# A change to a kernel

A Trainium2 kernel in raw Bass. Each change is traced through the code before it is run; then its result is given, and at the end why.

## The inputs

From the reference program:

~~~python
D_MODEL = 1024
BATCH = 1
SEQ = 256
DEPTH = 2
N_A = DEPTH // 2
N_B = DEPTH - N_A
CONV_W = 3
N_HEADS = 8
HEAD_DIM = D_MODEL // N_HEADS
BLOCK = 256
TOPK = 3
Q_CHUNK = 32
ROT_DIM = HEAD_DIM // 4
ROPE_THETA = 500000.0
MEM_LEN = 256
MEM_HEADS = 4
MEM_HEAD_DIM = D_MODEL // MEM_HEADS
D_FF = ((8 * D_MODEL + 3 * 256 - 1) // (3 * 256)) * 256
EPS = 1e-6
DEPTH_2 = 1
DN_HEADS = 8
DN_HEAD_DIM = 128
DN_WIDTH = DN_HEADS * DN_HEAD_DIM
CONV_K = 5
CHUNK = 64
MLA_HEADS = 8
Q_LORA = 512
KV_LORA = 256
NOPE_DIM = 128
ROPE_DIM = 64
V_DIM = 128
QK_DIM = NOPE_DIM + ROPE_DIM
MLA_WIDTH = MLA_HEADS * V_DIM
ROPE_THETA_2 = 10000.0
Q_BLOCK = 128
N_EXPERTS = 16
CAPACITY_FACTOR = 2
D_EXPERT = 1024
N_BRANCHES = 2
N_MOD = 6
IN_SPLITS = (3 * DN_WIDTH,
             DN_WIDTH,
             2 * DN_HEADS,
             2 * DN_HEADS,
             Q_LORA,
             KV_LORA,
             ROPE_DIM,
             N_BRANCHES * D_MODEL)
N_IN = sum(IN_SPLITS)
def setup_inputs(seed=0):
    out = dict(first_inputs(seed))
    for name, value in second_inputs(seed + 1).items():
        if name != "x":
            out[name + "_2"] = value
    return out
def setup_inputs(seed=0):
    import zlib
    import numpy as np
    out = dict(_drawn_inputs(seed))
    spreads = {}
    factors = {'norm_mem': 8.0,
     'norm_memkv': 8.0,
     'norm_ffn': 3.278,
     'norm_final': 2.714,
     'kv_norm': 8.0,
     'b_mod_2': 4.165,
     'g_mix_2': 5.612,
     'a_log_2': 2.745,
     'dn_o_gain_2': 8.0,
     'q_gain_2': 8.0,
     'w_uq_2': 3.131,
     'kv_gain_2': 8.0,
     'g_ffn_2': 5.005}
    for name, (base, spread) in spreads.items():
        noise = np.random.default_rng([zlib.crc32(name.encode()), seed]).standard_normal(out[name].shape)
        drawn = base * np.exp(spread * noise) if base else spread * noise
        out[name] = __import__('jax').numpy.asarray(drawn.astype(out[name].dtype))
    for name, factor in factors.items():
        out[name] = (out[name] * factor).astype(out[name].dtype)
    return out
~~~

## The kernel

This version passes the check below. Parts that the changes do not touch are left out, as marked.

~~~python
import math
import concourse.bass as bass
import numpy as np
from concourse import mybir
ALU = mybir.AluOpType
ACT = mybir.ActivationFunctionType
F32 = mybir.dt.float32
F32R = mybir.dt.float32r
I32 = mybir.dt.int32
AX_X = mybir.AxisListType.X
P = 128
EPS = 1e-6
# ... lines 13 to 16 left out
BANK = 512
SEQ = 256
D = 1024
KT = D // P
TT = SEQ // P
D_FF = 2816
FT = D_FF // P
ROT = 32
# ... lines 25 to 29 left out
ROPE_2 = 64
# ... lines 31 to 33 left out
TWO_PI = 2.0 * math.pi
# ... lines 35 to 37 left out
ROUND = 1.5 * 2.0**23
class Queue:
    def __init__(self, sem, chain):
        self.sem, self.n, self.ops = sem, 0, []
        self.chain, self.links = chain, 0
    def do(self, fn, *after):
        self.n += 1
        def run(e):
            for sem, value in after:
                e.wait_ge(sem, value)
            fn(e).then_inc(self.sem, 1)
        self.ops.append(run)
        return (self.sem, self.n)
    def raw(self, fn):
        self.ops.append(fn)
class Chain:
    def __init__(self, e, sem, base):
        self.e, self.sem, self.base, self.k = e, sem, base, 0
    def link(self, ins):
        self.k += 1
        ins.then_inc(self.sem, 1)
        self.e.wait_ge(self.sem, self.base + self.k)
def build(nc, A, out, debug=None):
    sbuf_at = {}
    top = [0]
    def place(name, shape, dt, offset=None):
        size = 4 * int(np.prod(shape[1:]))
        if offset is None:
            offset = top[0]
            top[0] += (size + 31) // 32 * 32
        sbuf_at[name] = offset
        return nc.alloc_sbuf_tensor_at(name, list(shape), dt, offset=BASE + offset)
    BASE = (nc.sbuf_base + 63) // 64 * 64
    S = {n: nc.alloc_semaphore(n) for n in (
        "pe_done", "act_done", "dve_done", "pool_done", "sp_done",
        "pe_chain", "act_chain", "dve_chain", "pool_chain",
        "hi_ready", "lo_ready", "chunk_used", "act_evac", "dve_evac")}
# ... lines 75 to 82 left out
    bank = [nc.alloc_psum_tensor(f"bank{b}", [P, BANK], F32) for b in range(8)]
    G = bank[:4]
    X = bank[4:]
# ... lines 86 to 89 left out
    h_hi = place("h_hi", [P, KT, SEQ], F32R)
    h_lo = place("h_lo", [P, KT, SEQ], F32R)
    xn = place("xn", [P, TT, D], F32)
    ident = place("ident", [P, P], F32)
    ones = place("ones", [P, P], F32)
    vcol = place("vcol", [P, 256], F32)
    small = place("small", [P, 192], F32)
    neg_half = place("neg_half", [P, 8], F32)
    swap1 = place("swap1", [ROT, ROT], F32)
    swap2 = place("swap2", [ROPE_2, ROPE_2], F32)
    rope1 = place("rope1", [ROT, 2, SEQ], F32)
    rope2 = place("rope2", [ROPE_2, 2, SEQ], F32)
    a_hi = place("a_hi", [P, FT, SEQ], F32R)
    a_lo = place("a_lo", [P, FT, SEQ], F32R)
    invf = place("invf", [ROPE_2, 2], F32)
    F0 = top[0]
    class Stream:
# ... lines 107 to 113 stand in the diff
        return (S["chunk_used"], RING + st.n)
    def act_evacs():
        return (S["act_evac"], st.evac_a)
    def dve_evacs():
        return (S["dve_evac"], st.evac_v)
    def finish(result=None):
        stored = nc.alloc_semaphore("stored")
        waits = [all_used(), dve_evacs(), act_evacs(), (S["dve_done"], dve.n), (S["pool_done"], pool.n)]
        if debug is not None:
            load_chunks(AHEAD, cols(A["conv_w_in"][0]), st.n)
        def store(e):
            for w in waits:
                e.wait_ge(*w)
            e.dma_start(out[0].rearrange("(t p) d -> p t d", p=P), (x if result is None else result)[:, :, :]).then_inc(stored, 16)
# ... lines 128 to 149 left out
        (dst, src), = parts
        h = dst.shape[1] // 2
        return [(dst[:, 0:h, :], src[:, 0:h, :]), (dst[:, h:2 * h, :], src[:, h:2 * h, :])]
    def load_chunks(n, source, base):
        def run(e):
            def one(c, u):
# ... lines 156 to 158 left out
                for dst, src in halves(source(c, raw[slot])):
                    e.dma_start(dst, src).then_inc(raw_in[slot], 16)
# ... lines 161 to 163 left out
    def hi_split(e, m, slot):
        e.wait_ge(raw_in[slot], (m - slot) * (LANDED // RING) + LANDED)
        e.wait_ge(S["chunk_used"], m + 1)
        e.activation(whi[slot][:, :], raw[slot][:, :], ACT.Copy).then_inc(S["hi_ready"], 1)
    def lo_split(e, m, slot):
        e.wait_ge(S["hi_ready"], m + 1)
        e.wait_ge(S["chunk_used"], m + 1)
        e.tensor_tensor(wlo[slot][:, :], raw[slot][:, :], whi[slot][:, :].bitcast(F32),
                        ALU.subtract).then_inc(S["lo_ready"], 1)
    def first_splits():
        for m in range(AHEAD):
            act.raw(lambda e, m=m: hi_split(e, m, m % RING))
            dve.raw(lambda e, m=m: lo_split(e, m, m % RING))
    def gemm(n, source, pe_chunk, act_chunk=None, dve_chunk=None, ready=(), act_ready=(),
             dve_ready=(), last=False, act_links=0, dve_links=0, pe_free=None, evac_every=True):
# ... lines 179 to 191 stand in the diff
                    if dve_chunk is not None:
                        e.wait_ge(S["dve_evac"], ev + c - 3)
                    else:
                        e.wait_ge(S["act_evac"], ea + c - 3)
# ... lines 196 to 204 left out
        def runner(split, chunk, waits, sem, evbase, links, chain):
            def run(e):
                def one(c, u):
                    splits(e, c, u, split, 0)
                    if chunk is not None:
                        if isinstance(c, int) and c == 0:
                            for s_, v_ in waits:
                                e.wait_ge(s_, v_)
                        e.wait_ge(S["chunk_used"], RING + base + c + 1)
                        ch = Chain(e, chain[0], chain[1] + c * links)
                        chunk(e, c, u, ch).then_inc(sem, 1)
                        assert ch.k == links, (ch.k, links)
                if chunk is not None:
                    for s_, v_ in waits:
                        e.wait_ge(s_, v_)
# ... lines 220 to 225 left out
        act.links += act_links * n
        dve.links += dve_links * n
        if act_chunk is not None:
            st.evac_a += n
# ... lines 230 to 235 stand in the diff
        k = K // P
        def source(c, slot):
            return [(slot[:, 0:k * width].rearrange("p (k n) -> p k n", k=k),
                     v[:, :, bass.ds(c * width + first, width)])]
        return source
    def chain_sources(*pairs):
        def source(c, slot):
            for n_, s_ in pairs:
                if c < n_:
                    return s_(c, slot)
                c -= n_
        return source
    def fm_chunk(bh, bl, width=256, kts=KT):
        def chunk(e, c, u, slot):
# ... lines 250 to 255 stand in the diff
                    ins = e.matmul(dst, wlo[slot][:, lo:hi_], bh[:, k, :], start=False,
                                   stop=(k == kts - 1))
            return ins
        return chunk
    def tm_chunk(bh, bl, width=256, kts=KT):
        def chunk(e, c, u, slot):
# ... lines 262 to 267 stand in the diff
                    e.matmul(dst, bh[:, k, xs], w1, start=False, stop=False)
                    ins = e.matmul(dst, bl[:, k, xs], w0, start=False, stop=(k == kts - 1))
            return ins
        return chunk
# ... lines 272 to 274 left out
    def copy_tm(dst, width=256):
# ... lines 276 to 278 left out
    def add_tm(dst, width=256):
        def chunk(e, c, u, ch):
            d = dst[:, :, bass.ds(c * width, width)]
            return e.tensor_tensor(d, d, G[u][:, :].rearrange("p (t n) -> p t n", t=TT), ALU.add)
        return chunk
# ... lines 284 to 286 left out
    vat, r = {}, 0
    for n_, k_ in VROWS:
        vat[n_] = r
        r += k_
    V1 = r
    vrow = place("vrow", [P, 2, P], F32, offset=sbuf_at["xn"])
    n_misc = 0
    def col(name, k=0):
        return vcol[:, vat[name] + k:vat[name] + k + 1]
# ... lines 296 to 304 stand in the diff
    def load_vectors(e):
        for n_, k_ in VROWS:
            src = A[n_]
            flat = src.rearrange(" ".join("abc"[:len(src.shape)]) + " -> (" + " ".join("abc"[:len(src.shape)]) + ")")
            e.dma_start(vrow[vat[n_]:vat[n_] + k_, 0, :], flat.rearrange("(k p) -> k p", p=P)).then_inc(misc, 16)
        w5 = A["conv_w_2"][0].rearrange("w (k p) -> (w k) p", p=P)
        e.dma_start(vrow[0:CONV2 * 24, 1, :], w5).then_inc(misc, 16)
        e.dma_start(invf[:, :], A["inv_freq"]).then_inc(pos_in, 16)
        for j, nm in enumerate(("positions", "positions_2")):
            e.dma_start(pos_i[:, j, :], A[nm].broadcast_to((ROPE_2, SEQ))).then_inc(pos_in, 16)
# ... lines 315 to 321 left out
    t_id = pool.do(lambda e: e.affine_select(out=ident[:, :], in_=ident[:, :], compare_op=ALU.not_equal,
                                             fill=1.0, base=0, pattern=[[-1, P]], channel_multiplier=1), t)
    for sw, n_ in ((swap1, ROT), (swap2, ROPE_2)):
# ... lines 325 to 330 left out
    t_swap = t
    act.raw(lambda e: e.wait_ge(*t_nh))
    for n_ in range(4):
        act.raw(lambda e, n_=n_: e.activation(small[:, 160 + n_:161 + n_], neg_half[:, 0:1], ACT.Copy).then_inc(S["act_evac"], 1))
        act.raw(lambda e, n_=n_: e.activation(small[:, 164 + n_:165 + n_], neg_half[:, 0:1], ACT.Copy).then_inc(S["chunk_used"], 1))
        dve.raw(lambda e, n_=n_: e.memset(small[:, 168 + n_:169 + n_], 0.0).then_inc(S["dve_evac"], 1))
        dve.raw(lambda e, n_=n_: e.memset(small[:, 172 + n_:173 + n_], 0.0).then_inc(S["lo_ready"], 1))
    first_splits()
    pe.do(lambda e: e.transpose(X[0][:, 0:V1], vrow[0:V1, 0, :], ident[0:V1, 0:V1]), MISC, t_id)
    t = pe.do(lambda e: e.transpose(X[0][:, 128:128 + 120], vrow[0:120, 1, :], ident[0:120, 0:120]))
    dve.do(lambda e: e.tensor_copy(vcol[:, 0:V1], X[0][:, 0:V1]), t)
    t_vcol = dve.do(lambda e: e.tensor_copy(vcol[:, 128:248], X[0][:, 128:248]))
# ... lines 343 to 364 stand in the diff
        slot_of["n"] += 1
        ss, rs = small[:, s0:s0 + 2], small[:, s0 + 2:s0 + 4]
        a_ = dve.do(lambda e: e.tensor_tensor_reduce(
            out=xn[:, 0, 0:width], in0=src[:, 0, :], in1=src[:, 0, :], scale=1.0, scalar=0.0,
            op0=ALU.mult, op1=ALU.add, accum_out=ss[:, 0:1]), *ready)
        b_ = act.do(lambda e: e.activation(xn[:, 1, 0:width], src[:, 1, :], ACT.Square,
                                           accum_out=ss[:, 1:2]), *ready)
# ... lines 372 to 406 stand in the diff
        def scores(h):
            b = h % 2
            w = list(ready) + ([xfree[b]] if xfree[b] else []) + ([t_soft[h - 2]] if h >= 2 else [])
# ... lines 410 to 414 left out
        def softmax(h, ts):
# ... lines 416 to 421 left out
            if causal is not None:
                tm = dve.do(lambda e: e.tensor_tensor(p3[:, :, :], s3, causal[:, :, :], ALU.add), ts, *wfree, *ready)
                src = p3[:, :, :]
                soft_free = tm
            else:
                tm = ts
                src = s3
            t = dve.do(lambda e: e.tensor_reduce(mx, src, AX_X, ALU.max), tm)
            t = dve.do(lambda e: e.tensor_scalar(nb, mx, -scale, None, ALU.mult), t)
            for t_ in range(TT):
                te = act.do(lambda e, t_=t_: e.activation(
# ... lines 433 to 455 left out
        def values(h, tc):
# ... lines 457 to 466 left out
            th = act.do(lambda e: e.activation(a_hi[:, h * kts:(h + 1) * kts, :], o3, ACT.Copy), tok, *free)
            tl = dve.do(lambda e: e.tensor_tensor(a_lo[:, h * kts:(h + 1) * kts, :], o3,
                                                  a_hi[:, h * kts:(h + 1) * kts, :].bitcast(F32),
# ... lines 470 to 475 stand in the diff
        for h in range(heads):
            if h + 1 < heads:
                ts = scores(h + 1)
            tc = turn(h, tp)
# ... lines 480 to 485 stand in the diff
    qT = place("qT", [P, KT, SEQ], F32, offset=F0)
    kT = place("kT", [P, KT, SEQ], F32, offset=F0 + 8192)
    vv = place("vv", [P, TT, D], F32, offset=F0 + 16384)
    mem = place("mem", [P, TT, D], F32, offset=F0 + 24640)
# ... lines 490 to 492 left out
    ht_f = place("ht_f", [P, 2, 2, SEQ], F32, offset=F0 + 38976)
    bc_flat = place("bc_flat", [P, 2 * KT * SEQ], F32, offset=F0)
# ... lines 495 to 501 left out
    mem_in = nc.alloc_semaphore("mem_in")
    def load_mem(e):
        e.dma_start(mem[:, :, :], A["mem"][0].rearrange("(t p) d -> p t d", p=P)).then_inc(mem_in, 16)
    act.raw(load_mem)
    t = pool.do(lambda e: e.memset(causal[:, :, :], 0.0))
    for t_ in range(TT):
# ... lines 508 to 510 left out
    t_causal = t
    def flat(v):
        return v
    th = norm_to_features(x, [(x_in, 16)], lambda k: col("norm_mix", k), None, [])
# ... lines 515 to 522 stand in the diff
        ch.link(e.tensor_tensor(z2, G[u][:, :].rearrange("p (k t) -> p k t", k=2), cT[:, k0:k0 + 2, :], ALU.mult))
        for k in (k0, k0 + 1):
            y = cT[:, k, :]
            for w in range(CONV1):
# ... lines 527 to 529 left out
                else:
                    ch.link(e.scalar_tensor_tensor(out=y, in0=zT[:, k, w:w + SEQ], scalar=wc, in1=y,
                                                   op0=ALU.mult, op1=ALU.add))
        y2 = cT[:, k0:k0 + 2, :]
        ch.link(e.tensor_tensor(y2, y2, bT[:, k0:k0 + 2, :], ALU.mult))
# ... lines 535 to 544 stand in the diff
        gemm(4, cols(W, first=D), tm_chunk(h_hi, h_lo), act_chunk=copy_tm(vv))
        tx = norm_to_features(x, [x_ready], lambda k: col("norm_mem", 8 * l + k), None, [all_used()])
        gemm(4, cols(A["mem_w_q"][l]), fm_chunk(h_hi, h_lo), act_chunk=copy_fm(qT), ready=[tx])
        def score(e, h, t_, dst):
            for k in (2 * h, 2 * h + 1):
                ins = e.matmul(dst, qT[:, k, t_ * P:(t_ + 1) * P], kT[:, k, :], start=(k == 2 * h), stop=(k == 2 * h + 1))
            return ins
        to = attention(4, 2, 256 ** -0.5, score, vv, (pb0, pb1), ptb, [act_evacs(), dve_evacs()], free=[all_used()])
        gemm(4, cols(A["mem_w_o"][l]), tm_chunk(a_hi, a_lo), dve_chunk=add_tm(x), ready=[to], last=last)
    def ffn(l, last=False):
        tx = norm_to_features(x, [dve_evacs()], lambda k: col("norm_ffn", 8 * l + k), None, [all_used()])
# ... lines 556 to 571 left out
        gemm(FT, source, fm_chunk(h_hi, h_lo), act_chunk=act_silu, dve_chunk=dve_gate, dve_links=2,
             ready=[tx], act_ready=[tx], dve_ready=[tx])
# ... lines 574 to 579 left out
        for t_ in range(TT):
            for hf in range(2):
                b = 2 * t_ + hf
                xs = x[:, t_, hf * BANK:(hf + 1) * BANK]
                tok = dve.do(lambda e, b=b, xs=xs: e.tensor_tensor(xs, xs, G[b][:, :], ALU.add), all_used())
# ... lines 585 to 600 left out
        gemm_straight(n, source, chunk, last=last)
    def gemm_straight(n, source, chunk, ready=(), last=False):
# ... lines 603 to 605 left out
        def run_pe(e):
            for sem, value in ready:
                e.wait_ge(sem, value)
# ... lines 609 to 622 left out
    def rope_fm(buf, tiles, tab, swap, rows, ready, tmp):
        n = (tiles + 1) // 2
        f = buf[0:rows, :, :].rearrange("p k t -> p (k t)")
        tf = tmp[0:rows, :, :].rearrange("p k t -> p (k t)")
        for j in range(n):
            kk = min(2, tiles - 2 * j)
            w = list(ready) + ([xfree[j % 4]] if xfree[j % 4] else [])
            cs = slice(j * BANK, j * BANK + kk * SEQ)
            tp = pe.do(lambda e, j=j, cs=cs, kk=kk: e.matmul(X[j % 4][0:rows, 0:kk * SEQ], swap[:, :], f[:, cs],
                                                             start=True, stop=True), *w, t_swap)
            td = dve.do(lambda e, j=j, cs=cs, kk=kk: e.tensor_tensor(
                tf[:, cs].rearrange("p (k t) -> p k t", k=kk),
                X[j % 4][0:rows, 0:kk * SEQ].rearrange("p (k t) -> p k t", k=kk),
                tab[:, 1:2, :].broadcast_to((rows, kk, SEQ)), ALU.mult), tp, t_rope, *ready)
            xfree[j % 4] = td
# ... lines 638 to 644 stand in the diff
    if debug == "ffn0":
# ... lines 646 to 662 stand in the diff
    A0 = sbuf_at["a_hi"]
    XN = sbuf_at["xn"]
    H_IN, DN_W = 4, DN_H * P
    C_Z, C_B, C_CQ, C_CKV, C_KR, C_G = 3072, 4096, 4128, 4640, 4896, 4960
# ... lines 667 to 669 left out
    KEEP = F0 + 43072
    mcol = place("mcol", [P, 4, KT], F32, offset=KEEP)
    dtb = place("dtb", [P, 2, 16], F32, offset=KEEP + 128)
    mod_in, gfin_in = nc.alloc_semaphore("mod_in"), nc.alloc_semaphore("gfin_in")
    def load_late(e):
        for w in (tx, all_used_ffn1):
            e.wait_ge(*w)
        e.dma_start(mod[:, :, :].rearrange("p v d -> p (v d)"),
                    A["b_mod_2"].broadcast_to((P, 6 * D))).then_inc(mod_in, 16)
        e.dma_start(gfin[:, :], A["norm_final"].rearrange("(a d) -> a d", a=1).broadcast_to((P, D))).then_inc(gfin_in, 16)
        for j, nm in enumerate(("a_log_2", "dt_bias_2")):
            e.dma_start(dtb[:, j, :], A[nm].rearrange("a b c -> a (b c)").broadcast_to((P, 16))).then_inc(gfin_in, 16)
# ... lines 682 to 689 left out
    t4 = dve.do(lambda e: e.tensor_tensor(h_lo[:, :, 0:P], cb[:, :, :], h_hi[:, :, 0:P].bitcast(F32), ALU.subtract), t3)
# ... lines 691 to 698 left out
    rs, t = rstd_rows(x, [tx, t4], D, "")
    nfin = []
    for t_ in range(TT):
        nfin.append(dve.do(lambda e, t_=t_, rs=rs: e.scalar_tensor_tensor(
# ... lines 703 to 708 stand in the diff
    t_mod = dve_evacs()
# ... lines 710 to 730 stand in the diff
    vm = place("vm", [P, TT, D], F32, offset=F0 + 24576)
    AU = 14 * SEQ * 4
    lat = place("lat", [P, 6, SEQ], F32, offset=A0 + AU)
    krr = place("krr", [ROPE_2, 1, SEQ], F32, offset=A0 + AU + 6144)
    qr = place("qr", [ROPE_2, 8, SEQ], F32, offset=sbuf_at["a_lo"] + AU)
    ab = place("ab", [P, TT, 32], F32, offset=KEEP + 288)
    gemm(3, cols(Win, first=C_CQ), fm_chunk(h_hi, h_lo), act_chunk=copy_fm(lat[:, :, :]), ready=[th], act_ready=[th])
    def kr_source(c, slot):
        v = Win.rearrange("(k p) n -> p k n", p=P)
        dst = slot[:, 0:KT * 96].rearrange("p (k n) -> p k n", k=KT)
# ... lines 741 to 747 left out
        for t_ in range(TT):
# ... lines 749 to 759 left out
    gemm(1, kr_source, kr_chunk, act_chunk=kr_evac)
# ... lines 761 to 764 left out
    for j, (k0, k1) in enumerate(((0, 4), (4, 6))):
        for k in range(k0, k1):
            tp = pe.do(lambda e, j=j, k=k, k0=k0, k1=k1: e.matmul(X[j][:, 0:SEQ], ones[:, :], sq[:, k, :],
                                                                  start=(k == k0), stop=(k == k1 - 1)), t, xfree[j])
        t2 = dve.do(lambda e, j=j, n_=(k1 - k0) * P: e.tensor_scalar(rl[:, j, :], X[j][:, 0:SEQ], 1.0 / n_, EPS, ALU.mult, ALU.add), tp, th)
        xfree[j] = t2
        t3 = act.do(lambda e, j=j: e.activation(rl[:, j, :], rl[:, j, :], ACT.Sqrt), t2)
        t3 = dve.do(lambda e, j=j: e.reciprocal(rl[:, j, :], rl[:, j, :]), t3)
        for k in range(k0, k1):
            g_ = col("q_gain_2", k) if j == 0 else col("kv_gain_2", k - 4)
            t4 = dve.do(lambda e, j=j, k=k, g_=g_: e.scalar_tensor_tensor(
# ... lines 776 to 778 left out
    def uq_chunk(e, c, u, slot):
# ... lines 780 to 784 left out
        for hh in range(2):
            for (m, o, dst) in ((P, 0, G[u][:, hh * SEQ:(hh + 1) * SEQ]),
                                (64, P, X[c % 2][0:64, hh * SEQ:(hh + 1) * SEQ])):
                for k in range(4):
                    a_ = k * 384 + hh * 192 + o
# ... lines 790 to 810 left out
        for t_ in range(TT):
# ... lines 812 to 827 left out
        xfree[b] = act_evacs()
    t1 = rope_fm(qr, 8, rope2, swap2, ROPE_2, [act_evacs()], xn_rope)
    t1 = rope_fm(krr, 1, rope2, swap2, ROPE_2, [act_evacs(), t1], xn_rope)
# ... lines 831 to 839 left out
    gemm(4, cols(Win, first=C_G + D), tm_chunk(h_hi, h_lo), act_chunk=sig_tm(gat, ACT.Sigmoid), act_ready=[to], ready=[])
# ... lines 841 to 860 left out
    TT_ = place("TT_", [P, TT, NS, CH], F32, offset=A0 + 4096)
# ... lines 862 to 864 left out
    AT = place("AT", [P, TT, NS, CH], F32, offset=A0 + 20480)
# ... lines 866 to 891 left out
        pool.do(lambda e, b=b, cs=cs: e.memset(blk[cs, cs], 1.0), t)
        pool.do(lambda e, b=b, cs=cs: e.memset(hal[cs, b, :], 1.0), t)
        t2 = pool.do(lambda e, b=b, cs=cs: e.memset(tri[cs, :, cs], 1.0), t)
        pool.do(lambda e, cs=cs: e.affine_select(out=id64[cs, :], in_=id64[cs, :], compare_op=ALU.not_equal,
                                                 fill=1.0, base=0, pattern=[[-1, CH]], channel_multiplier=1), t2)
        pool.do(lambda e, cs=cs: e.affine_select(out=tri[cs, 0, cs], in_=tri[cs, 0, cs], compare_op=ALU.is_ge,
                                                 fill=0.0, base=0, pattern=[[1, CH]], channel_multiplier=-1), t2)
        pool.do(lambda e, cs=cs: e.affine_select(out=tri[cs, 1, cs], in_=tri[cs, 1, cs], compare_op=ALU.is_ge,
                                                 fill=0.0, base=0, pattern=[[-1, CH]], channel_multiplier=1), t2)
# ... lines 901 to 922 left out
    t1 = dve.do(lambda e: e.tensor_scalar(s2, s1, -1.0, None, ALU.mult), t)
    t1 = dve.do(lambda e: e.tensor_tensor(s2, s2, s1, ALU.min), t1)
    t1 = act.do(lambda e: e.activation(s2, s2, ACT.Exp), t1)
    t2 = act.do(lambda e: e.activation(dtb[:, 0, :], dtb[:, 0, :], ACT.Exp), (gfin_in, 48))
    t1 = act.do(lambda e: e.activation(s2, s2, ACT.Ln, bias=1.0), t1)
    t1 = dve.do(lambda e: e.scalar_tensor_tensor(out=s1, in0=s1, scalar=0.0, in1=s2, op0=ALU.max, op1=ALU.add), t1, t)
    t1 = dve.do(lambda e: e.scalar_tensor_tensor(out=gg, in0=s1, scalar=-1.0, in1=dtb[:, 0:1, :].broadcast_to((P, TT, 16)),
                                                 op0=ALU.mult, op1=ALU.mult), t1, t2)
    for t_ in range(TT):
# ... lines 932 to 937 left out
        tp = pe.do(lambda e, b=b: e.matmul(X[0][:, 64 + 32 * b:96 + 32 * b], hal[:, b, :], ggf, start=True, stop=True))
    v3 = lambda a_: a_.rearrange("p (t s) -> p t s", t=TT)
    t1 = dve.do(lambda e: e.tensor_copy(gc, v3(X[0][:, 0:32])), tp)
    t2 = dve.do(lambda e: e.tensor_tensor(s1, v3(X[0][:, 32:64]), gc, ALU.subtract), t1)
    t3 = act.do(lambda e: e.activation(glb[:, :, :], X[0][:, 64:128].rearrange("p (b s) -> p b s", b=2), ACT.Exp), tp, t2)
    xfree[0] = t3
    t1 = act.do(lambda e: e.activation(eg, gc, ACT.Exp), t1)
# ... lines 945 to 950 left out
    for grp in range(2):
# ... lines 952 to 982 left out
        gemm(6, conv_source, fm_chunk(h_hi, h_lo), act_chunk=act_pad, dve_chunk=dve_conv, dve_links=9,
             ready=group_free, act_ready=group_free + [tz], dve_ready=[tz])
# ... lines 985 to 998 left out
        for n_, (src, dst) in enumerate(((kf, kt_), (vf, vt_))):
# ... lines 1000 to 1007 left out
        for t_ in range(TT):
# ... lines 1009 to 1015 left out
        for n_, g_ in enumerate((gc, beta)):
            for t_ in range(TT):
                gv = streams(g_, h0)[:, t_, :, :]
                for d_ in range(2):
                    tb_ = dve.do(lambda e, t_=t_, d_=d_, gv=gv: e.tensor_tensor(
# ... lines 1021 to 1027 left out
        for n_, other in enumerate((kf, qf)):
# ... lines 1029 to 1043 left out
        for t_ in range(TT):
# ... lines 1045 to 1056 left out
            tb_ = dve.do(lambda e, t_=t_: e.tensor_tensor(as4(f4(Tm, t_)), as4(f4(Tm, t_)), mk(0), ALU.mult), tb_, t_masks)
            tb_ = dve.do(lambda e, t_=t_: e.tensor_tensor(as4(f4(Tm, t_)), as4(f4(Tm, t_)), g4(t_, 0), ALU.mult), tb_, tqk)
# ... lines 1059 to 1077 left out
        for l in range(1, 6):
# ... lines 1079 to 1098 left out
            for t_ in range(TT):
# ... lines 1100 to 1102 left out
                t_T = dve.do(lambda e, t_=t_: e.tensor_tensor(f4(TT_, t_), f4(TT_, t_), X[t_][:, :].rearrange("p (s j) -> p s j", s=NS), ALU.subtract), tp2)
# ... lines 1104 to 1107 left out
        for step in range(4):
            for d_ in range(2):
# ... lines 1110 to 1162 left out
                if step:
                    t3 = dve.do(lambda e, od=od, w3=w3, d_=d_, b4=b4: e.tensor_tensor(od, w3(G[2 + d_]), b4(eg), ALU.mult), tq, t_tm)
                    t3 = dve.do(lambda e, od=od, w3=w3, d_=d_: e.tensor_tensor(od, od, w3(G[d_]), ALU.add), tin, t3)
# ... lines 1166 to 1169 left out
                else:
                    t3 = pool.do(lambda e, oo=oo, od=od: e.tensor_tensor(oo, oo, od, ALU.add), t3, o_done)
# ... lines 1172 to 1181 left out
    gemm(4, cols(Win, first=C_Z), tm_chunk(h_hi, h_lo), act_chunk=sig_tm(zs, ACT.Silu), ready=t_o, act_ready=t_o)
# ... lines 1183 to 1187 left out
    t = dve.do(lambda e: e.tensor_reduce(rh, osq[:, :, :], AX_X, ALU.add), t)
    t = dve.do(lambda e: e.tensor_scalar(rh, rh, 1.0 / P, EPS, ALU.mult, ALU.add), t)
    t = act.do(lambda e: e.activation(rh, rh, ACT.Sqrt), t)
    t = dve.do(lambda e: e.reciprocal(rh2, rh), t)
# ... lines 1192 to 1197 stand in the diff
                for t_ in range(TT):
                    k = 2 * j + kk
                    tp = pe.do(lambda e, j=j, kk=kk, k=k, t_=t_: e.transpose(
                        X[j][:, kk * SEQ + t_ * P:kk * SEQ + (t_ + 1) * P],
# ... lines 1202 to 1204 left out
            if gain is None:
                th = act.do(lambda e, x3=x3, dsl=dsl: e.activation(a_hi[:, dsl, :], x3, ACT.Copy), tp, *free)
                tl = dve.do(lambda e, x3=x3, dsl=dsl: e.tensor_tensor(a_lo[:, dsl, :], x3, a_hi[:, dsl, :].bitcast(F32), ALU.subtract), th, *free)
            else:
                th = act.do(lambda e, x3=x3, dsl=dsl: e.activation(a_hi[:, dsl, :], x3, ACT.Copy, scale=gain), tp, *free)
                tl = dve.do(lambda e, x3=x3, dsl=dsl: e.scalar_tensor_tensor(
# ... lines 1211 to 1216 stand in the diff
    t_zs_free = t
    gemm(4, cols(Win, first=C_G), tm_chunk(h_hi, h_lo), act_chunk=sig_tm(zs, ACT.Sigmoid), act_ready=[t_zs_free])
    t_gat = act_evacs()
# ... lines 1220 to 1241 left out
    th = norm_to_features(x, [t_x1], lambda k: mcol[:, 3, k:k + 1], lambda k: mcol[:, 2, k:k + 1], [all_used()])
    E, C = N_EXP, CAP
# ... lines 1244 to 1246 left out
    SG = place("SG", [P, TT, E * C], F32, offset=A0 + 4096)
# ... lines 1248 to 1269 left out
                                                        base=b_, pattern=[[-1, C]], channel_multiplier=1), t)
    t_comb = t
    Wr = A["w_router_2"][0].rearrange("(k p) n -> p k n", p=P)
    def r_source(c, slot):
# ... lines 1274 to 1279 stand in the diff
            ins = e.matmul(G[u][0:E, 0:SEQ], w1, h_hi[:, k, :], start=False, stop=(k == KT - 1))
        return ins
    gemm(1, r_source, r_chunk, ready=[th], act_ready=cap_free,
         act_chunk=lambda e, c, u, ch: e.activation(lg[:, :], G[u][0:E, 0:SEQ], ACT.Copy))
    for t_ in range(TT):
        tp = pe.do(lambda e, t_=t_: e.transpose(X[0][:, t_ * E:(t_ + 1) * E], lg[:, t_ * P:(t_ + 1) * P], ident[0:E, 0:E]), act_evacs(), xfree[0])
# ... lines 1286 to 1290 left out
    xfree[0] = t
# ... lines 1292 to 1294 left out
    t_aff = dve.do(lambda e: e.tensor_tensor(a0, a0, col3(sm[:, 2, :]), ALU.mult), t)
    for t_ in range(TT):
        tp = pe.do(lambda e, t_=t_: e.transpose(X[1][0:E, t_ * P:(t_ + 1) * P], a0[:, t_, :], ident[:, :]), t_aff, xfree[1])
    t = dve.do(lambda e: e.tensor_copy(cur[:, 0, :], X[1][0:E, 0:SEQ]), tp, *cap_free)
    xfree[1] = t
    for r_ in range(C // 8):
        a_, b_ = r_ % 2, (r_ + 1) % 2
# ... lines 1302 to 1304 left out
    t1 = dve.do(lambda e: e.memset(lg[:, :], 0.0), act_evacs(), tp)
    t = dve.do(lambda e: e.tensor_tensor_scan(ps[:, :], mk_[:, :], lg[:, :], 0.0, ALU.add, ALU.add), t, t1)
    t = dve.do(lambda e: e.tensor_tensor(ps[:, :], ps[:, :], mk_[:, :], ALU.mult), t)
    for t_ in range(TT):
        tp = pe.do(lambda e, t_=t_: e.transpose(X[0][:, t_ * E:(t_ + 1) * E], ps[:, t_ * P:(t_ + 1) * P], ident[0:E, 0:E]), t, xfree[0])
    t = dve.do(lambda e: e.tensor_copy(a1, l3), tp)
    xfree[0] = t
    e4 = lambda buf, t_: buf[:, t_, :].rearrange("p (e c) -> p e c", e=E)
    for t_ in range(TT):
# ... lines 1314 to 1316 left out
        tb_ = dve.do(lambda e, t_=t_: e.tensor_tensor(
            e4(SG, t_), e4(Sa, t_), a0[:, t_, :].rearrange("p (e a) -> p e a", a=1).broadcast_to((P, E, C)), ALU.mult), ta)
    for k in range(KT):
        b = k % 4
        for t_ in range(TT):
            tp = pe.do(lambda e, b=b, k=k, t_=t_: e.matmul(X[b][:, :], xn[:, t_, k * P:(k + 1) * P], Sa[:, t_, :],
                                                           start=(t_ == 0), stop=(t_ == 1)), ta, tb_, xfree[b])
        xfree[b] = act.do(lambda e, b=b, k=k: e.activation(xeT[:, k, :], X[b][:, :], ACT.Identity,
                                                           bias=mcol[:, 2, k:k + 1], scale=mcol[:, 3, k:k + 1]), tp, *cap_free)
    t_xe = xfree[3]
    for g_ in range(E // 4):
        for t_ in range(TT):
            tp = pe.do(lambda e, g_=g_, t_=t_: e.transpose(X[g_ % 4][:, t_ * P:(t_ + 1) * P], SG[:, t_, g_ * P:(g_ + 1) * P], ident[:, :]), tb_, xfree[g_ % 4])
# ... lines 1330 to 1333 left out
    sx, sgu, scb, shd, sdn, sye = (nc.alloc_semaphore(n_) for n_ in
# ... lines 1335 to 1353 left out
    def sp_experts(e):
        def load(W_, x_, m, j):
            slot = (base + j) % RING
            e.wait_ge(S["lo_ready"], m + j + 1)
            for dst, src in halves([(raw[slot][:, :].rearrange("p (k n) -> p k n", k=KT),
                                     W_[:, bass.ds(x_, 1), :, j * 256:(j + 1) * 256].rearrange("p a k n -> p (a k) n"))]):
                e.dma_start(dst, src).then_inc(raw_in[slot], 16)
# ... lines 1361 to 1416 left out
    def act_experts(e):
# ... lines 1418 to 1420 left out
        def sp_(m, j, n_=1):
# ... lines 1422 to 1424 left out
        def xe_hi(x_, q):
            e.wait_ge(S["chunk_used"], RING + m_gu(x_) + 0 - (4 if not (isinstance(x_, int) and x_ == 0) else 0))
            e.activation(xes[q % 2][:, :, 0:C], xeT[:, :, bass.ds(x_ * C, C)], ACT.Copy).then_inc(echain_a, 1)
        def step(x_, q, first):
# ... lines 1429 to 1435 left out
            e.activation(gus[:, 0, BANK:D], G[1][0:64, :], ACT.Copy).then_inc(sgu, 1)
# ... lines 1437 to 1449 left out
        def xe_next(x_, q):
            if isinstance(x_, int) and x_ == E - 1:
                return
            e.activation(xes[(q + 1) % 2][:, :, 0:C], xeT[:, :, bass.ds(x_ * C + C, C)], ACT.Copy).then_inc(echain_a, 1)
# ... lines 1454 to 1529 left out
    for t_ in range(TT):
# ... lines 1531 to 1545 left out
    for t_ in range(TT):
        dve.do(lambda e, t_=t_, rs=rs: e.scalar_tensor_tensor(
            out=x[:, t_, :], in0=x[:, t_, :], scalar=rs[:, t_:t_ + 1], in1=gf2[:, :],
            op0=ALU.mult, op1=ALU.mult), t, (g2_in, 16))
# ... lines 1550 to 1561 left out
    arrays, A = {}, {}
    for name, value in list(inputs.items()) + list(constants().items()):
        a = np.ascontiguousarray(value)
        arrays[f"in_{name}_dram"] = a
        A[name] = nc.dram_tensor(f"in_{name}_dram", a.shape, mybir.dt.from_np(a.dtype), kind="ExternalInput").ap()
# ... lines 1567 to 1570 left out
~~~

## The check

Each version is built for the chip and then run in the instruction-level simulator with its race detector on. The run must end, and the outputs must be finite and agree with the reference within bounds. A version can fail by a data race, a semaphore race, a deadlock, NaN or inf, wrong values, a read of memory that it has not written, or a refusal by the build. The simulator fills memory that was never written with NaN and refuses most reads of bytes that still belong to an earlier tile.

## Change 1, to the kernel above

~~~diff
--- before.py
+++ after.py
@@ -107,7 +107,7 @@
         n = 0
         evac_a = 4
         evac_v = 4
-        split = 0
+        tiles = None
     st = Stream()
     TOTAL = [None]
     def all_used():
@@ -179,13 +179,16 @@
         base = st.n
         ea, ev = st.evac_a, st.evac_v
         load_chunks(n, source, base)
+        tiles = [tiles_of[r] for r in ready if r in tiles_of]
         def run_pe(e):
             for sem, value in ready:
-                e.wait_ge(sem, value)
+                if (sem, value) not in tiles_of:
+                    e.wait_ge(sem, value)
             e.wait_ge(S["act_evac"], ea)
             e.wait_ge(S["dve_evac"], ev)
             def one(c, u):
                 slot = (base + u) % RING
+                st.tiles = tiles[0] if tiles and u == 0 else None
                 e.wait_ge(S["hi_ready"], base + c + 1)
                 e.wait_ge(S["lo_ready"], RING + base + c + 1)
                 if evac_every:
@@ -230,6 +233,10 @@
         if dve_chunk is not None:
             st.evac_v += n
         st.n += n
+    tiles_of = {}
+    def wait_tile(e, k):
+        if st.tiles is not None and (k == 0 or st.tiles[k] != st.tiles[k - 1]):
+            e.wait_ge(*st.tiles[k])
     def cols(W, width=256, first=0):
         K = W.shape[0]
         v = W.rearrange("(k p) n -> p k n", p=P)
@@ -250,6 +257,8 @@
             for f in range(width // P):
                 dst = G[u][:, f * SEQ:(f + 1) * SEQ]
                 for k in range(kts):
+                    if f == 0:
+                        wait_tile(e, k)
                     lo, hi_ = k * width + f * P, k * width + (f + 1) * P
                     e.matmul(dst, whi[slot][:, lo:hi_], bh[:, k, :], start=(k == 0), stop=False)
                     e.matmul(dst, whi[slot][:, lo:hi_], bl[:, k, :], start=False, stop=False)
@@ -262,6 +271,8 @@
             for t in range(TT):
                 dst = G[u][:, t * width:(t + 1) * width]
                 for k in range(kts):
+                    if t == 0:
+                        wait_tile(e, k)
                     xs = slice(t * P, (t + 1) * P)
                     w0, w1 = whi[slot][:, k * width:(k + 1) * width], wlo[slot][:, k * width:(k + 1) * width]
                     e.matmul(dst, bh[:, k, xs], w0, start=(k == 0), stop=False)
@@ -296,9 +307,9 @@
     misc = nc.alloc_semaphore("vectors_in")
     x_in = nc.alloc_semaphore("x_in")
     pos_in = nc.alloc_semaphore("positions_in")
-    pos_i = place("pos_i", [ROPE_2, 2, SEQ], I32, offset=F0)
-    pos_f = place("pos_f", [ROPE_2, 2, SEQ], F32, offset=F0 + 2048)
-    ang = place("ang", [ROPE_2, 4, SEQ], F32, offset=F0 + 4096)
+    pos_i = place("pos_i", [ROPE_2, 2, SEQ], I32, offset=sbuf_at["a_hi"])
+    pos_f = place("pos_f", [ROPE_2, 2, SEQ], F32, offset=sbuf_at["a_hi"] + 2048)
+    ang = place("ang", [ROPE_2, 8, SEQ], F32, offset=sbuf_at["a_hi"] + 4096)
     def load_x(e):
         e.dma_start(x[:, :, :], A["x"][0].rearrange("(t p) d -> p t d", p=P)).then_inc(x_in, 16)
     act.raw(load_x)
@@ -343,22 +354,20 @@
     xfree = {0: t_vcol, 1: None, 2: None, 3: None}
     def w5col(w, k):
         return vcol[:, 128 + w * 24 + k:129 + w * 24 + k]
-    for j, (tab, n_) in enumerate(((rope1, ROT), (rope2, ROPE_2))):
-        tp_ = dve.do(lambda e, j=j: e.tensor_copy(pos_f[:, j, :], pos_i[:, j, :]), (pos_in, 48))
-        t = dve.do(lambda e, j=j: e.tensor_scalar(ang[:, 0, :], pos_f[:, j, :], invf[:, j:j + 1], None, ALU.mult), tp_, t)
+    t = t_swap
+    for j in range(2):
+        tp_ = pool.do(lambda e, j=j: e.tensor_copy(pos_f[:, j, :], pos_i[:, j, :]), (pos_in, 48))
+        t = pool.do(lambda e, j=j: e.tensor_scalar(ang[:, 0, :], pos_f[:, j, :], invf[:, j:j + 1], None, ALU.mult), tp_, t)
         for q, shift in ((0, 0.25), (1, 0.0)):
-            t = dve.do(lambda e, q=q, s_=shift: e.tensor_scalar(ang[:, 1, :], ang[:, 0, :], 1.0 / TWO_PI, s_, ALU.mult, ALU.add), t)
-            t = dve.do(lambda e: e.tensor_scalar(ang[:, 2, :], ang[:, 1, :], ROUND, None, ALU.add), t)
-            t = dve.do(lambda e: e.tensor_scalar(ang[:, 1, :], ang[:, 2, :], -ROUND, None, ALU.add), t)
-            src = 0
+            t = pool.do(lambda e, s_=shift: e.tensor_scalar(ang[:, 1, :], ang[:, 0, :], 1.0 / TWO_PI, s_, ALU.mult, ALU.add), t)
+            t = pool.do(lambda e: e.tensor_scalar(ang[:, 2, :], ang[:, 1, :], ROUND, None, ALU.add), t)
+            t = pool.do(lambda e: e.tensor_scalar(ang[:, 1, :], ang[:, 2, :], -ROUND, None, ALU.add), t)
             for part, (a_, b_) in zip((TP1, TP2, TP3), ((0, 2), (2, 3), (3, 2))):
-                t = dve.do(lambda e, p_=part, a_=a_, b_=b_: e.scalar_tensor_tensor(
-                    out=ang[:, b_, :], in0=ang[:, 1, :], scalar=-p_, in1=ang[:, a_, :],
-                    op0=ALU.mult, op1=ALU.add), t)
-            t = dve.do(lambda e, s_=shift: e.tensor_scalar(ang[:, 3, :], ang[:, 2, :], s_ * TWO_PI, 3.1415925, ALU.add, ALU.min), t)
-            t = dve.do(lambda e: e.tensor_scalar(ang[:, 2, :], ang[:, 3, :], -3.1415925, None, ALU.max), t)
-            t = act.do(lambda e, q=q, tab=tab, n_=n_: e.activation(tab[:, q, :], ang[0:n_, 2, :], ACT.Sin), t)
-    t_rope = t
+                t = pool.do(lambda e, p_=part, b_=b_: e.tensor_scalar(ang[:, b_, :], ang[:, 1, :], -p_, None, ALU.mult), t)
+                t = pool.do(lambda e, a_=a_, b_=b_: e.tensor_tensor(ang[:, b_, :], ang[:, b_, :], ang[:, a_, :], ALU.add), t)
+            t = pool.do(lambda e, s_=shift: e.tensor_scalar(ang[:, 3, :], ang[:, 2, :], s_ * TWO_PI, 3.1415925, ALU.add, ALU.min), t)
+            t = pool.do(lambda e, j=j, q=q: e.tensor_scalar(ang[:, 4 + 2 * j + q, :], ang[:, 3, :], -3.1415925, None, ALU.max), t)
+    t_ang = t
     slot_of = {"n": 0}
     def rstd_rows(src, ready, width, tag):
         s0 = (slot_of["n"] % 8) * 8
@@ -372,35 +381,55 @@
         t = dve.do(lambda e: e.tensor_scalar(rs, ss, 1.0 / width, EPS, ALU.mult, ALU.add), a_, b_)
         t = pool.do(lambda e: e.tensor_tensor(ss, rs, neg_half[:, 0:2], ALU.pow), t, t_nh)
         return ss, t
-    def norm_to_features(src, ready, gain, bias, free, dst=(h_hi, h_lo), xt=None):
+    def norm_rows(src, ready):
         rs, t = rstd_rows(src, ready, D, "")
         t0 = dve.do(lambda e: e.tensor_scalar(xn[:, 0, :], src[:, 0, :], rs[:, 0:1], None, ALU.mult), t)
         t1 = act.do(lambda e: e.activation(xn[:, 1, :], src[:, 1, :], ACT.Copy, scale=rs[:, 1:2]), t)
-        tls = {}
+        return [t0, t1]
+    def turn_rows(src, ready):
+        toks = []
         for j in range(KT // 2):
-            xt = ht_f[:, j % 2, :, :]
-            war = [tls[j - 2]] if j >= 2 else []
+            w = list(ready) + [t_id] + ([xfree[j]] if xfree[j] else [])
             for kk in range(2):
                 for t_ in range(TT):
                     k = 2 * j + kk
-                    w = [t0, t1, t_id] + ([xfree[j]] if xfree[j] else [])
                     tp = pe.do(lambda e, j=j, kk=kk, k=k, t_=t_: e.transpose(
                         X[j][:, kk * SEQ + t_ * P:kk * SEQ + (t_ + 1) * P],
-                        xn[:, t_, k * P:(k + 1) * P], ident[:, :]), *w)
+                        src[:, t_, k * P:(k + 1) * P], ident[:, :]), *w)
+                    w = []
+            toks.append(tp)
+        return toks
+    def split_features(toks, gain, bias, free, also=()):
+        tls = []
+        for j in range(KT // 2):
+            tp = toks[j]
+            if bias is None:
+                pair = [(2 * j + kk, X[j][:, kk * SEQ:(kk + 1) * SEQ]) for kk in range(2)]
+                for k, xj in pair:
+                    th = act.do(lambda e, k=k, xj=xj: e.activation(h_hi[:, k, :], xj, ACT.Copy, scale=gain(k)),
+                                tp, t_vcol, *free)
+                for k, xj in pair:
+                    tl = dve.do(lambda e, k=k, xj=xj: e.scalar_tensor_tensor(
+                        out=h_lo[:, k, :], in0=xj, scalar=gain(k), in1=h_hi[:, k, :].bitcast(F32),
+                        op0=ALU.mult, op1=ALU.subtract), th)
+                xfree[j] = tl
+                tls += [tl, tl]
+                continue
+            xt = ht_f[:, j % 2, :, :]
+            war = [tls[2 * j - 4]] if j >= 2 else []
             for kk in range(2):
                 k = 2 * j + kk
-                g_, b_ = gain(k), (bias(k) if bias else None)
-                te = dve.do(lambda e, j=j, kk=kk, k=k, g_=g_, b_=b_, xt=xt: e.tensor_scalar(
-                    xt[:, kk, :], X[j][:, kk * SEQ:(kk + 1) * SEQ], g_, b_, ALU.mult,
-                    *((ALU.add,) if bias else ())), tp, t_vcol, *war)
+                te = dve.do(lambda e, j=j, kk=kk, k=k, xt=xt: e.tensor_scalar(
+                    xt[:, kk, :], X[j][:, kk * SEQ:(kk + 1) * SEQ], gain(k), bias(k), ALU.mult, ALU.add), tp, *also, *war)
             xfree[j] = te
-            th = act.do(lambda e, j=j, xt=xt: e.activation(dst[0][:, 2 * j:2 * j + 2, :], xt, ACT.Copy),
-                        te, *free)
+            th = act.do(lambda e, j=j, xt=xt: e.activation(h_hi[:, 2 * j:2 * j + 2, :], xt, ACT.Copy), te, *free)
             tl = dve.do(lambda e, j=j, xt=xt: e.tensor_tensor(
-                dst[1][:, 2 * j:2 * j + 2, :], xt,
-                dst[0][:, 2 * j:2 * j + 2, :].bitcast(F32), ALU.subtract), th)
-            tls[j] = tl
-        return tl
+                h_lo[:, 2 * j:2 * j + 2, :], xt, h_hi[:, 2 * j:2 * j + 2, :].bitcast(F32), ALU.subtract), th)
+            tls += [tl, tl]
+        tiles_of[tls[-1]] = tls
+        return tls[-1]
+    def norm_to_features(src, ready, gain, bias, free):
+        return split_features(turn_rows(xn, norm_rows(src, ready)), gain, bias, free)
     def attention(heads, kts, scale, score, v, pbuf, ptbuf, ready, causal=None, free=(), dh=None):
         t_soft, t_pt, t_pv, t_fin = {}, {}, {}, {}
         sc0 = 64
@@ -470,6 +499,7 @@
                                                   ALU.subtract), th, *free)
             xfree[3] = tl
             return tl
+        tls = []
         ts = scores(0)
         tp = softmax(0, ts)
         xfree_s = {}
@@ -480,6 +510,8 @@
             if h + 1 < heads:
                 tp = softmax(h + 1, ts)
             tl = values(h, tc)
+            tls += [tl] * kts
+        tiles_of[tl] = tls
         xfree[0] = xfree[1] = t_soft[heads - 1]
         return tl
     xn_rope = place("xn_rope", [P, KT, SEQ], F32, offset=sbuf_at["xn"])
@@ -515,8 +547,12 @@
     t_z0 = pool.do(lambda e: e.memset(zT[:, :, 0:CONV1 - 1], 0.0))
     W = A["conv_w_in"][0]
     gemm(8, cols(W), fm_chunk(h_hi, h_lo), act_chunk=lambda e, c, u, ch: e.activation(
-        bc_flat[:, bass.ds(c * BANK, BANK)], G[u][:, :], ACT.Copy), ready=[th], act_ready=[t_rope])
+        bc_flat[:, bass.ds(c * BANK, BANK)], G[u][:, :], ACT.Copy), ready=[th])
     t_bc = act_evacs()
+    for j, (tab, n_) in enumerate(((rope1, ROT), (rope2, ROPE_2))):
+        for q in range(2):
+            t_rope = act.do(lambda e, j=j, q=q, tab=tab, n_=n_: e.activation(tab[:, q, :], ang[0:n_, 4 + 2 * j + q, :], ACT.Sin), t_ang)
+    mem_rows = norm_rows(mem, [(mem_in, 16), th])
     def conv_chunk(e, c, u, ch):
         k0 = 2 * c
         z2 = zT[:, k0:k0 + 2, CONV1 - 1:PADZ]
@@ -535,10 +571,11 @@
         ch.link(e.tensor_copy(a_hi[:, k0:k0 + 2, :], y2))
         return e.tensor_tensor(a_lo[:, k0:k0 + 2, :], y2, a_hi[:, k0:k0 + 2, :].bitcast(F32), ALU.subtract)
     gemm(4, cols(W, first=2 * D), fm_chunk(h_hi, h_lo), dve_chunk=conv_chunk, dve_links=9,
-         dve_ready=[t_bc, t_z0])
-    gemm(4, cols(A["conv_w_out"][0]), tm_chunk(a_hi, a_lo), dve_chunk=add_tm(x), ready=[dve_evacs()])
-    def mem_attention(l, x_ready, last=False):
-        tm_ = norm_to_features(mem, [(mem_in, 16), act_evacs(), dve_evacs()], lambda k: col("norm_memkv", 8 * l + k), None, [all_used()])
+         dve_ready=[t_bc, t_z0, t_rope])
+    t_conv_out = dve_evacs()
+    t_memkv = split_features(turn_rows(xn, mem_rows), lambda k: col("norm_memkv", k), None, [all_used()])
+    gemm(4, cols(A["conv_w_out"][0]), tm_chunk(a_hi, a_lo), dve_chunk=add_tm(x), ready=[t_conv_out])
+    def mem_attention(l, x_ready, tm_, last=False):
         W = A["mem_w_kv"][l]
         gemm(4, cols(W), fm_chunk(h_hi, h_lo), act_chunk=copy_fm(kT), ready=[tm_],
              act_ready=[x_ready])
@@ -638,7 +675,7 @@
         b3 = buf[0:rows, 0:tiles, :]
         t = dve.do(lambda e: e.tensor_tensor(b3, b3, tab[:, 0:1, :].broadcast_to((rows, tiles, SEQ)), ALU.mult), td, tp)
         return dve.do(lambda e: e.tensor_tensor(b3, b3, tmp[0:rows, 0:tiles, :], ALU.add), t)
-    mem_attention(0, dve_evacs())
+    mem_attention(0, dve_evacs(), t_memkv)
     if debug == "mem0":
         return finish()
     tx = ffn(0)
@@ -646,17 +683,18 @@
         return finish()
     th = norm_to_features(x, [tx], lambda k: col("kv_norm", k), None, [all_used()])
     gemm(4, cols(A["w_kv"]), fm_chunk(h_hi, h_lo), act_chunk=copy_fm(kT), ready=[th])
+    t1 = rope_fm(kT, KT, rope1, swap1, ROT, [act_evacs(), th], xn_rope)
     gemm(4, cols(A["w_kv"], first=D), tm_chunk(h_hi, h_lo), act_chunk=copy_tm(vv))
-    th = norm_to_features(x, [tx], lambda k: col("norm_mix", 8 + k), None, [all_used()])
+    th = norm_to_features(x, [tx, t1], lambda k: col("norm_mix", 8 + k), None, [all_used()])
     gemm(4, cols(A["moba_w_q"][0]), fm_chunk(h_hi, h_lo), act_chunk=copy_fm(qT), ready=[th])
-    t1 = rope_fm(kT, KT, rope1, swap1, ROT, [act_evacs()], xn_rope)
-    t1 = rope_fm(qT, KT, rope1, swap1, ROT, [act_evacs(), t1], xn_rope)
+    t1 = rope_fm(qT, KT, rope1, swap1, ROT, [act_evacs(), t1, th], xn_rope)
+    t_memkv = norm_to_features(mem, [(mem_in, 16), t1], lambda k: col("norm_memkv", 8 + k), None, [all_used()])
     def score1(e, h, t_, dst):
         return e.matmul(dst, qT[:, h, t_ * P:(t_ + 1) * P], kT[:, h, :], start=True, stop=True)
     to = attention(8, 1, 128 ** -0.5, score1, vv, (pb0, pb1), ptb, [act_evacs(), t1, t_causal],
                    causal=causal, free=[all_used()])
     gemm(4, cols(A["moba_w_o"][0]), tm_chunk(a_hi, a_lo), dve_chunk=add_tm(x), ready=[to])
-    mem_attention(1, dve_evacs())
+    mem_attention(1, dve_evacs(), t_memkv)
     tx = ffn(1)
     if debug == "first":
         return finish()
@@ -703,6 +741,7 @@
             out=x[:, t_, :], in0=x[:, t_, :], scalar=rs[:, t_:t_ + 1], in1=gfin[:, :],
             op0=ALU.mult, op1=ALU.mult), t, (gfin_in, 48)))
     t_x0 = nfin[-1]
+    turned = turn_rows(xn, norm_rows(x, [t_x0, t4]))
     gemm(24, cols(A["w_mod_2"][0]), mod_chunk, ready=[t4], dve_ready=[(mod_in, 16)],
          dve_chunk=lambda e, c, u, ch: e.tensor_tensor(
              mflat[:, bass.ds(c * 256, 256)], mflat[:, bass.ds(c * 256, 256)], G[u][:, 0:256], ALU.add))
@@ -710,21 +749,23 @@
     dg = place("dg", [P, KT, P], F32, offset=XN + 4096)
     if debug == "x0":
         return finish()
-    tcol = None
-    for j, v_ in enumerate((0, 1, 3, 4)):
-        t = dve.do(lambda e, v_=v_: e.tensor_tensor(
+    def columns(j, v_, gain, after):
+        t = dve.do(lambda e: e.tensor_tensor(
             dg[:, :, :], mod[:, v_, :].rearrange("p (k q) -> p k q", k=KT),
-            ident[:, :].rearrange("p (a q) -> p a q", a=1).broadcast_to((P, KT, P)), ALU.mult),
-            t_mod, t_id, *([tcol] if tcol else [t_x0]))
-        tcol = dve.do(lambda e, j=j: e.tensor_reduce(mcol[:, j, :], dg[:, :, :], AX_X, ALU.add), t)
-    for j, nm in ((1, "g_mix_2"), (3, "g_ffn_2")):
-        tcol = dve.do(lambda e, j=j, nm=nm: e.scalar_tensor_tensor(
-            out=mcol[:, j, :], in0=mcol[:, j, :], scalar=1.0, in1=vcol[:, vat[nm]:vat[nm] + KT],
-            op0=ALU.add, op1=ALU.mult), tcol)
+            ident[:, :].rearrange("p (a q) -> p a q", a=1).broadcast_to((P, KT, P)), ALU.mult), t_mod, t_id, *after)
+        t = dve.do(lambda e: e.tensor_reduce(mcol[:, j, :], dg[:, :, :], AX_X, ALU.add), t)
+        if gain:
+            t = dve.do(lambda e: e.scalar_tensor_tensor(
+                out=mcol[:, j, :], in0=mcol[:, j, :], scalar=1.0, in1=vcol[:, vat[gain]:vat[gain] + KT],
+                op0=ALU.add, op1=ALU.mult), t)
+        return t
+    tcol = columns(0, 0, None, turned)
+    tcol = columns(1, 1, "g_mix_2", [tcol])
+    th = split_features(turned, lambda k: mcol[:, 1, k:k + 1], lambda k: mcol[:, 0, k:k + 1], [all_used()], also=[tcol])
+    tcol = columns(2, 3, None, [tcol])
+    tcol = columns(3, 4, "g_ffn_2", [tcol])
     tg = dve.do(lambda e: e.tensor_copy(gt[:, 0, :], mod[:, 2, :]), t_mod)
     tg = dve.do(lambda e: e.tensor_copy(gt[:, 1, :], mod[:, 5, :]), t_mod)
-    th = norm_to_features(x, [t_x0, tcol, tg], lambda k: mcol[:, 1, k:k + 1], lambda k: mcol[:, 0, k:k + 1],
-                          [all_used()])
     Win = A["w_in_2"][0]
     qn = place("qn", [P, 8, SEQ], F32, offset=F0 + 8192)
     kn = place("kn", [P, 8, SEQ], F32, offset=F0 + 16384)
@@ -1192,6 +1233,7 @@
     t = dve.do(lambda e: e.tensor_tensor(of, of, rh2.rearrange("p (s a) -> p s a", a=1).broadcast_to((P, 16, P)), ALU.mult), t)
     t = dve.do(lambda e: e.tensor_tensor(of, of, zs[:, :, :].rearrange("p t (h d) -> p (t h) d", h=8), ALU.mult), t, act_evacs())
     def to_features(src, ready, gain, free):
+        tls = []
         for j in range(KT // 2):
             w = list(ready) + [xfree[j]]
             for kk in range(2):
@@ -1211,6 +1253,8 @@
                     out=a_lo[:, dsl, :], in0=x3, scalar=gain, in1=a_hi[:, dsl, :].bitcast(F32),
                     op0=ALU.mult, op1=ALU.subtract), th, *free)
             xfree[j] = tl
+            tls += [tl, tl]
+        tiles_of[tl] = tls
         return tl
     ov = o_all[:, :, :, :].rearrange("p t h d -> p t (h d)")
     tf = to_features(ov, [t], col("dn_o_gain_2"), t_o)
@@ -1274,6 +1318,7 @@
         return [(slot[:, 0:KT * E].rearrange("p (k n) -> p k n", k=KT), Wr)]
     def r_chunk(e, c, u, slot):
         for k in range(KT):
+            wait_tile(e, k)
             w0, w1 = whi[slot][:, k * E:(k + 1) * E], wlo[slot][:, k * E:(k + 1) * E]
             e.matmul(G[u][0:E, 0:SEQ], w0, h_hi[:, k, :], start=(k == 0), stop=False)
             e.matmul(G[u][0:E, 0:SEQ], w0, h_lo[:, k, :], start=False, stop=False)
~~~

### Trace

1. The hunks in order.
   - `Stream`: `split` becomes `tiles`.
   - `gemm`: a `ready` token that is a key of `tiles_of` is no longer waited for at the start. `st.tiles` is set when `u == 0`.
   - `wait_tile` is new, and is called in `fm_chunk` (f = 0), `tm_chunk` (t = 0) and `r_chunk`.
   - `pos_i`, `pos_f` and `ang` move from F0 to `a_hi`; `ang` grows to 8 rows.
   - The angle arithmetic moves from Vector to GpSimd. The four Sin calls move behind the first gemm.
   - `norm_to_features` splits into `norm_rows`, `turn_rows` and `split_features` (xn, banks X[0..3], h_hi/h_lo, ht_f).
   - `attention` and `to_features` record their tile tokens.
   - Conv: `t_rope` moves to the conv gemm's `dve_ready`. The memory normalisation is issued around the conv gemm.
   - Layer 1: the K rope moves before the V gemm, and the memory normalisation moves before attention.
   - Modulation: turning x0 precedes the 24-chunk gemm, and `columns` replaces the loop.

2. Tile waits. Chunk 0 has `u == 0`, so `st.tiles` is the token's list. At f = 0 (or t = 0) k runs 0 to 7: k = 0 waits, and later k wait where the token changes. With `tls += [tl, tl]` the waits fall at k = 0, 2, 4, 6. Chunk 1 gets `None`, but PE has already passed all of them. If a loop meets u = 0 again, it repeats a wait on a count that only grows. Could an index run out? The lists have 4·2 entries in `split_features` and `to_features`, and 4·2 or 8·1 in the printed attention calls; kts is 8 at the printed uses. The test is against `ready` tuples, and `st.tiles` is set inside `one`, so no stale list reaches a printed chunk function.

3. Does a tile token cover both halves? In `split_features` without bias, both ACT writes of a pair precede the two Vector writes, which wait for the last `th`; the ACT counter at that value includes both `h_hi` tiles. The recorded `tl` is the pair's second write, so counts on `dve_done` cover the first. Attention's `tl` waits on its head's `th` and is repeated `kts` times; `to_features` likewise. Each `k` is covered.

4. Do other chunk functions lose a wait? `r_chunk` receives `th` and calls `wait_tile`. `kr_chunk` has no `ready` and follows a gemm that waited for all of `th`. `mod_chunk` gets `t4`, which is no key, so it is waited for normally. `gemm` uses only `tiles[0]`, so two keys in one `ready` would lose the second; no printed call passes two. The gemms in lines 790 to 860 and 1220 to 1241 are left out.

5. Angles in `a_hi`. `pos_i` occupies 0–2048, `pos_f` 2048–4096, `ang` 4096–12288; `a_hi` has 22·256·4 = 22528 bytes. The first printed writer of `a_hi` is `conv_chunk`. Could it overwrite `ang` before Sin reads it? `dve_ready=[t_bc, t_z0, t_rope]` is waited for at the start of the Vector run, and `t_rope` is the last of the four Sin calls. The dropped `act_ready=[t_rope]` protected F0 under `bc_flat`, where the positions no longer lie.

6. Arithmetic on GpSimd. Operands are SBUF fp32, one int32 copy source and a [64,1] scalar; none is PSUM, which the Trainium skill's GPSIMD page forbids. Steps (0,2), (2,3), (3,2): row b gets −p·ang1, then adds row a, and a ≠ b each time. The first overwrites row 2 after `ang1` has taken it. Results go to rows 4, 5, 6, 7 for (j,q) = (0,0) to (1,1), matching the Sin index. Every operation waits on `t`, which also answers the page's warning that consecutive Pool instructions are no barrier. `pos_in` 48 is the three loads.

7. Splitting the fused multiply-add stores the product in fp32 and then adds. Could that change the angle? The skill gives the Vector ALU as FP32 with chained stages, so the two forms should agree to rounding, and the range clamp to ±3.1415925 remains. No fault follows.

8. First memory normalisation. `norm_rows(mem, [(mem_in, 16), th])` scribbles on `xn`; `th` implies the last transpose of x has read it. The result waits in `xn` during the conv gemm, whose printed operands include G, zT, cT, bT and a, but not `xn`. On PE the turn comes after the conv matmuls and waits for `mem_rows` and `xfree[j]`. The split's ACT writes wait `all_used()`, taken after the conv gemm raised `st.n`, so `h_hi` is no longer read. `conv_w_out` uses only a_hi/a_lo. `kT`, over the conv buffers, is written after `act_ready=[x_ready]`.

9. Is there a cycle? Sin waits for Pool, Pool waits for DMA. Conv's Vector run waits for Sin, which follows the first gemm's ACT run, and that needs only earlier Vector work. Mem's ACT square follows Sin, and the turn follows both. Every token names an operation issued earlier in the program, so the token waits close no loop among themselves.

10. PSUM. Bank j is written by four transposes; `toks[j]` is the last. ACT reads both halves, then Vector waits `th`, so the two never read the bank together. `xfree[j] = tl` holds the next PE write. During the modulation gemm X holds the turned x0; the printed evacuation there uses `G[u][:, 0:256]`, and `columns` uses no bank. `mod_chunk`'s body is left out.

11. Layer 1. The K rope waits `[act_evacs(), th]`: K is fully copied and the transposes have finished with `xn`, which is its scratch. `norm_mix` waits `t1`, the last read of that scratch. The Q rope waits `th` for the same reason, and the memory rows wait Q's `t1`. `h_hi` is rewritten after `all_used()`, past the Q gemm. It must then live through attention: does attention write h or xn? Printed lines write p3, a_hi, a_lo and small; the placements of pb0, pb1 and ptb are left out, though mem ends at 24640 + 8192 = 32832 and ht_f begins at 38976, leaving exactly three 2048-byte buffers. Attention's first scores wait `xfree`, set by the split.

12. Modulation. `norm_rows(x, [t_x0, t4])` follows the last read of `cb`. `dg` lies on the upper half of `xn`, and `columns(0, 0, None, turned)` waits all four turn tokens. Later calls chain on `tcol`, so `dg` is reduced before it is refilled. The split waits `also=[tcol]`, after columns 0 and 1. In the biased branch `war` is `tls[2*j-4]`: j = 2 takes tls[0], j = 3 takes tls[2], the tokens of j = 0 and 1, matching ht_f's two buffers.

13. `tg` is no longer in `th`'s chain. Could `qn` at F0+8192 overwrite `mod` before it is copied? The `rl` operations on Vector are issued after `tg`, and the latent normalisation ends in later `dve_done` counts. The uq gemm's `ready` is left out; it must read those latents, so a later count than `tg` stands in between. The later `mcol` columns precede the ffn normalisation through PE's wait on a later Vector count.

14. Operand legality of the new split: ACT Copy with a [P,1] scale and the PSUM-plus-SBUF `scalar_tensor_tensor` match the forms in `to_features`; all start at partition 0, so no quadrant mismatch arises.

15. No certain or possible fault is met in the printed lines. The riskiest new access is the rewrite of `h_hi`/`h_lo` ahead of layer 1's attention, with PE starting on partial tiles; `[all_used()]` and the per-k `e.wait_ge(*st.tiles[k])` close it. The remaining doubt is in left-out gemm calls and placements. The forecast is a pass.

Verdict before the run: it passes the check (chance of passing: 86 in 100).

### Result

The version passed the check.

## Why change 1 passed

A near version failed with a data race:

~~~text
PsumBankConflict: PSUM bank conflict (core 0): DVE READ(bank4) and the earlier Activation READ(bank4) both use PSUM bank 4, partitions 0-31, and nothing orders them: the earlier instruction is Activation instruction #32 and engine DVE is only synchronized with Activation instructions through #31.
Prior Instruction I-12964 : ACT Activation wait:S[dve_done]>=2 out=[dt.float32r@h_hi_62_set+256:[[2048, 128], [1, 256]]] in=[dt.float32@bank4_set+256:[[512, 128], [1, 256]], 0, dt.float32@vcol_67_set+1:[[256, 128], [1, 1]], 0] func=ActivationFunctionType.Copy  update:S[act_done]++1
[cut]
~~~

From that version to this one:

~~~diff
--- before.py
+++ after.py
@@ -405,8 +405,9 @@
             tp = toks[j]
             if bias is None:
-                for kk in range(2):
-                    k, xj = 2 * j + kk, X[j][:, kk * SEQ:(kk + 1) * SEQ]
+                pair = [(2 * j + kk, X[j][:, kk * SEQ:(kk + 1) * SEQ]) for kk in range(2)]
+                for k, xj in pair:
                     th = act.do(lambda e, k=k, xj=xj: e.activation(h_hi[:, k, :], xj, ACT.Copy, scale=gain(k)),
                                 tp, t_vcol, *free)
+                for k, xj in pair:
                     tl = dve.do(lambda e, k=k, xj=xj: e.scalar_tensor_tensor(
                         out=h_lo[:, k, :], in0=xj, scalar=gain(k), in1=h_hi[:, k, :].bitcast(F32),
@@ -1318,4 +1319,5 @@
     def r_chunk(e, c, u, slot):
         for k in range(KT):
+            wait_tile(e, k)
             w0, w1 = whi[slot][:, k * E:(k + 1) * E], wlo[slot][:, k * E:(k + 1) * E]
             e.matmul(G[u][0:E, 0:SEQ], w0, h_hi[:, k, :], start=(k == 0), stop=False)
~~~

It could most easily have broken in the bias-free branch of `split_features`, where Activation and Vector both read the same bank `X[j]`. The near version alternated the engines per `kk`. Vector's `h_lo` operation for kk = 0 waited only for the Copy of kk = 0, while Activation could already run the Copy of kk = 1 on the other half of that bank.

The message fits. Activation #32 writes `h_hi_62_set+256` (k = 1), reads `bank4_set+256` with `vcol_67_set+1`, and is printed with the wait `dve_done>=2`, which is `t_vcol`; the code also makes it wait for `tp`, but for no `h_lo` operation of Vector, which reads that bank. Vector "is only synchronized with Activation instructions through #31". Bank 4 is `X[0]`. The Vector operation itself is cut; it is likely the k = 0 `scalar_tensor_tensor`.

Here `pair` runs both Activation Copies first, so `th` names the second one. Both Vector reads wait for it. `xfree[j] = tl` then holds the next transposes into the bank, and the next j uses another bank.

The rule comes from the message and the PSUM page: two engines may not use one bank and quadrant at once, reads against reads and disjoint columns included. The page reports PSUM_COLLISION and mostly wrong data for that on trn2. No chip run of the near version is shown.

The trace in hindsight. Step 10 decided it: "ACT reads both halves, then Vector waits `th`".

Step 6 is false in "Every operation waits on `t`": both `tensor_copy` calls wait only for `(pos_in, 48)`. They are harmless, since each writes its own `pos_f` row and the `tensor_scalar` that reads it waits for `tp_`.

Step 4 is false in saying that the gemms in lines 790 to 860 are left out: the one at line 840, `gemm(4, cols(Win, first=C_G + D), ...)`, is printed. It passes `ready=[]`, so it loses no wait.

Step 11's "exactly three 2048-byte buffers" rests on left-out placements; 38976 − 32832 = 6144 is right, but what fills it is not printed. Step 12's "last read of `cb`" and step 13's "it must read those latents" also rest on left-out lines, as does step 4 for gemm calls not printed.

The pass settles these doubts for the simulator; it settles nothing for the chip.

To carry over. When a loop that splits one PSUM bank between ScalarE and VectorE is reordered, check that the later engine waits for the earlier engine's last access to that bank, even if both only read and the columns differ.
